# A change to a kernel

A Trainium2 kernel in raw Bass. Each change is traced through the code before it is run; then its result is given, and at the end why.

## The inputs

From the reference program:

~~~python
D_MODEL = 1024
BATCH = 1
SEQ = 256
DEPTH = 2
HEAD_DIM = 64
A_HEADS = 8
A_KV = 2
B_HEADS = 8
B_KV = 2
C_HEADS = 16
D_FF = 2816
GRID_W = 64
Q_BLOCK = 128
WINDOW = 128
NA_KH = 8
NA_KW = 16
ROPE_THETA = 10000.0
EPS = 1e-6
EVEN_IN = (A_HEADS + 2 * A_KV + B_HEADS + 2 * B_KV) * HEAD_DIM
EVEN_OUT = (A_HEADS + B_HEADS) * HEAD_DIM
ODD_IN = 3 * C_HEADS * HEAD_DIM
ODD_OUT = C_HEADS * HEAD_DIM
NEG_INF = -1e30
DEPTH_2 = 1
N_META = 16
BLK = 128
META_BLK = BLK
MLA_HEADS = 6
MLA_Q_RANK = 256
MLA_KV_RANK = 128
MLA_NOPE = 64
MLA_ROPE = 32
MLA_V = 64
DIFF_HEADS = 4
DIFF_QK = 32
DIFF_V = 2 * DIFF_QK
SWA_HEADS = 6
SWA_KV_HEADS = 2
SWA_HD = 64
REL_BUCKETS = 32
REL_MAX_DIST = 128
N_BIAS_HEADS = DIFF_HEADS + SWA_HEADS
D_FF_2 = -(-(8 * D_MODEL) // (3 * 256)) * 256
NEG_INF_2 = -1e30
D_IN = sum(IN_WIDTHS)
IN_OFFSETS = tuple(sum(IN_WIDTHS[:i + 1]) for i in range(len(IN_WIDTHS) - 1))
D_MIX = MLA_HEADS * MLA_V + DIFF_HEADS * DIFF_V + SWA_HEADS * SWA_HD
def setup_inputs(seed=0):
    out = dict(first_inputs(seed))
    for name, value in second_inputs(seed + 1).items():
        if name != "x":
            out[name + "_2"] = value
    return out
def setup_inputs(seed=0):
    import zlib
    import numpy as np
    out = dict(_drawn_inputs(seed))
    spreads = {}
    factors = {'a_q_norm': 5.744,
     'a_k_norm': 6.304,
     'b_sink': 8.0,
     'c_rel_bias': 2.761,
     'attn_norm_2': 3.943,
     'mla_q_norm_2': 8.0,
     'mla_kv_norm_2': 8.0,
     'diff_lambda_2': 64.0,
     'diff_subln_2': 39.177,
     'swa_sinks_2': 43.236,
     'ffn_norm_2': 4.041,
     'final_norm_2': 8.119}
    for name, (base, spread) in spreads.items():
        noise = np.random.default_rng([zlib.crc32(name.encode()), seed]).standard_normal(out[name].shape)
        drawn = base * np.exp(spread * noise) if base else spread * noise
        out[name] = __import__('jax').numpy.asarray(drawn.astype(out[name].dtype))
    for name, factor in factors.items():
        out[name] = (out[name] * factor).astype(out[name].dtype)
    return out
~~~

## The kernel

This version passes the check below. Parts that the changes do not touch are left out, as marked.

~~~python
import math
from contextlib import ExitStack
import numpy as np
import concourse.bass as bass
from concourse import mybir
F32 = mybir.dt.float32
F32R = mybir.dt.float32r
ACT = mybir.ActivationFunctionType
ALU = mybir.AluOpType
AX = mybir.AxisListType
P = 128
D = 1024
SEQ = 256
TT = SEQ // P
KT = D // P
FF = 2816
FT = FF // P
RING = 6
BLK = 1024
# ... lines 20 to 22 left out
GRID_W = 64
ROWS = SEQ // GRID_W
KH, KW = 8, 16
META = 16
KEYS2 = SEQ + META
KEY_AT = (0, P + META)
META_AT = P
SEEN = (P + META, KEYS2)
# ... lines 31 to 33 left out
N_BIAS = 10
REACH = KEYS2 - 1
NB_DIST = REACH + SEQ + 1
# ... lines 37 to 54 left out
M_DK, M_DV, M_SK, M_SV, M_CKV, M_KR, M_KRR, M_TMP1, M_TMP2, M_V, M_SQ, M_ROT = (
    0, 256, 512, 640, 768, 896, 928, 1056, 1088, 1120, 1504, 1632)
MWORK = 2144
MROWS = 64
# ... lines 59 to 108 left out
def constants():
    parts = constant_parts()
# ... lines 111 to 160 left out
N_PB = 4
ALL_UNITS = EVEN_U + ODD_U + SECOND_U
SECOND_PAIRS = [SECOND_U[i:i + 2] for i in range(0, len(SECOND_U), 2)]
# ... lines 164 to 198 left out
def build(nc, a, out):
    ctx = ExitStack()
    with ctx:
        def sb(name, shape, dt=F32):
            return ctx.enter_context(nc.sbuf_tensor("sb_" + name, shape, dt))
        def sem(name):
            return ctx.enter_context(nc.semaphore(name))
        w_raw = sb("w_raw", [P, RING, BLK])
        w_hi = sb("w_hi", [P, RING, BLK], F32R)
# ... lines 208 to 237 left out
        dist_dram = nc.dram_tensor("dist_dram", [N_BIAS, 2, NB_DIST], F32, kind="Internal").ap()
        near_dram = nc.dram_tensor("near_dram", [16, GRID_W, 2 * ROWS - 1, GRID_W], F32, kind="Internal").ap()
        far_dram = nc.dram_tensor("far_dram", [N_BIAS, SEQ, KEYS2], F32, kind="Internal").ap()
        gu = ctx.enter_context(nc.psum_tensor("gu", [P, 2, 2, 512], F32))
# ... lines 242 to 304 left out
        k_gain, sub_gain = head_gain[:, 0:HD], head_gain[:, HD:2 * HD]
        loaded = [sem(f"loaded{i}") for i in range(RING)]
        gain_rows_loaded, gain_turned, gain_ready = sem("gain_rows_loaded"), sem("gain_turned"), sem("gain_ready")
# ... lines 308 to 314 stand in the diff
        row_squares = sem("row_squares")
        sums_added, sums_made, mean_ready = sem("sums_added"), sem("sums_made"), sem("mean_ready")
        last_squares, last_gained, low_ready, high_ready, low_stored = (
            sem("last_squares"), sem("last_gained"), sem("low_ready"), sem("high_ready"), sem("low_stored"))
        rows_made, rows_copied, x_scaled = sem("rows_made"), sem("rows_copied"), sem("x_scaled")
        k_turned, k_copied, chunk_ready = sem("k_turned"), sem("k_copied"), sem("chunk_ready")
        latent_scaled, rot_copied, diff_scaled, diff_turned = sem("latent_scaled"), sem("rot_copied"), sem("diff_scaled"), sem("diff_turned")
        rot_half, w_qb_loaded = sem("rot_half"), sem("w_qb_loaded")
        meta_squares, meta_rstd, meta_xn_ready, meta_turned = sem("meta_squares"), sem("meta_rstd"), sem("meta_xn_ready"), sem("meta_turned")
        meta_hi, meta_split, out_squares, out_rstd = sem("meta_hi"), sem("meta_split"), sem("out_squares"), sem("out_rstd")
        half_copied, gu_summed, tanh_done, gated_ready = sem("half_copied"), sem("gu_summed"), sem("tanh_done"), sem("gated_ready")
        hidden_ready, hidden_hi, hidden_split = sem("hidden_ready"), sem("hidden_hi"), sem("hidden_split")
        y_first, dve_step, y_bank = sem("y_first"), sem("dve_step"), sem("y_bank")
        proj_ready, head_sums, head_rstd, prep_done = sem("proj_ready"), sem("head_sums"), sem("head_rstd"), sem("prep_done")
        meta_ready, job_done, job_copied = sem("meta_ready"), sem("job_done"), sem("job_copied")
        meta_exchanged = sem("meta_exchanged")
        scores_ready, max_ready, exp_ready = sem("scores_ready"), sem("max_ready"), sem("exp_ready")
        probs_ready, probs_turned, probs_t_ready = sem("probs_ready"), sem("probs_turned"), sem("probs_t_ready")
        pv_done, out_hi, out_split = sem("pv_done"), sem("out_hi"), sem("out_split")
        last_gain_loaded = sem("last_gain_loaded")
        q_table_loaded, even_row_made, even_row_copied = sem("q_table_loaded"), sem("even_row_made"), sem("even_row_copied")
        raw_copied, swapped, q_half, q_ready = sem("raw_copied"), sem("swapped"), sem("q_half"), sem("q_ready")
        keys_squared = sem("keys_squared")
        qk_ready, odd_row_made, odd_row_copied = sem("qk_ready"), sem("odd_row_made"), sem("odd_row_copied")
        near_gathered, near_loaded, near_masked, near_stored = sem("near_gathered"), sem("near_loaded"), sem("near_masked"), sem("near_stored")
        lam_sums, lam_exp, dist_done, dist_ready = sem("lam_sums"), sem("lam_exp"), sem("dist_done"), sem("dist_ready")
        tables_ready, diff_hi, diff_split = sem("tables_ready"), sem("diff_hi"), sem("diff_split")
        row_made, row_copied, scaled = sem("row_made"), sem("row_copied"), sem("scaled")
        expanded, ident_loaded = sem("expanded"), sem("ident_loaded")
        diff_copied, latent_made = sem("diff_copied"), sem("latent_made")
        latent_copied, latent_loaded = sem("latent_copied"), sem("latent_loaded")
# ... lines 346 to 361 left out
        MIX = {
# ... lines 363 to 384 left out
        def _(sp):
# ... lines 386 to 390 left out
            def ffn_loads(n0, gate, up, down):
# ... lines 392 to 397 left out
                def rows(n, slot, f):
                    src = down[bass.ds(f * P, P), :].rearrange("p (k c) -> p k c", k=1)
# ... lines 400 to 402 left out
                first = 0
                if n0 == 0:
# ... lines 405 to 408 left out
                    first = 1
# ... lines 410 to 420 left out
            for step in PLAN:
                if step[0] == "ffn":
                    ffn_loads(FIRST[step[1]], *FFN_W[step[2]])
                if step[0] == "mix":
                    w_in, groups, w_out, _, _ = MIX[step[2]]
# ... lines 426 to 435 left out
                    if step[2] == "second":
# ... lines 437 to 448 left out
                        for h0, h1 in SWA_PAIRS:
                            if h1 - h0 == 1:
                                load(n, n % RING, w_in_v[:, :, IN2_SQ + HD * h0:IN2_SQ + HD * h0 + P], (KT, P))
                            else:
                                sp.wait_ge(lo_done, n - RING + 1)
                                dst = w_raw[:, n % RING, :].rearrange("p (k c) -> p k c", k=KT)
                                for i, h in enumerate((h0, h1)):
                                    c0 = IN2_SQ + HD * h
                                    sp.dma_start(dst[:, :, HD * i:HD * i + HD], w_in_v[:, :, c0:c0 + HD]).then_inc(loaded[n % RING], 16)
# ... lines 458 to 477 left out
        def _(pool):
# ... lines 479 to 483 left out
            def sum_inner_squares():
                acc = sq_acc[:, 1, :]
                pool.wait_ge(inner_squares, 2)
                chain(nc.gpsimd.tensor_tensor(acc, inner_sq[:, 0, :], inner_sq[:, 1, :], ALU.add))
                pool.wait_ge(inner_squares, 3)
                chain(nc.gpsimd.tensor_tensor(acc, acc, inner_sq[:, 2, :], ALU.add))
                pool.wait_ge(inner_squares, 4)
                chain(nc.gpsimd.tensor_tensor(acc, acc, inner_sq[:, 3, :], ALU.add))
                nc.gpsimd.tensor_tensor(acc[:, 0:SEQ], acc[:, 0:SEQ], acc[:, SEQ:2 * SEQ], ALU.add).then_inc(inner_added, 1)
            def power(dst, src, rows=P):
                return nc.gpsimd.tensor_tensor(dst, src, minus_half[0:rows, :].broadcast_to([rows, src.shape[1]]), ALU.pow)
# ... lines 495 to 500 stand in the diff
                    return
                if j == 7:
                    sum_inner_squares()
                pool.wait_ge(mean_ready, i)
                if j == 7:
# ... lines 506 to 510 left out
                    chain(nc.gpsimd.tensor_scalar(m7, m7, 1.0, EPS, ALU.mult, ALU.add))
# ... lines 512 to 515 left out
            def rows_rstd(done, count, rows, c, sem_out):
                pool.wait_ge(done, count)
                chain(nc.gpsimd.tensor_scalar(mean_sq[0:rows, c:c + 1], sq_sum[0:rows, c:c + 1], 1.0 / D, EPS, ALU.mult, ALU.add))
# ... lines 519 to 524 left out
            def scale_latents():
# ... lines 526 to 536 left out
                nc.gpsimd.tensor_scalar(v, v, hrstd[0:MROWS, 4:5], None, ALU.mult).then_inc(latent_scaled, 1)
# ... lines 538 to 562 left out
            def axial_keys():
# ... lines 564 to 567 left out
                parts = lambda z: z.rearrange("p (h a c) -> p h a c", h=2, a=2)
# ... lines 569 to 595 left out
            def expand_biases():
# ... lines 597 to 599 left out
                for at, key, n in ((KEY_AT[0], 0, P), (KEY_AT[1], P, P), (META_AT, -META, META)):
                    table_at = 0 if at == META_AT else NB_DIST
                    src = bass.AP(dist_dram.tensor, table_at + REACH + key, [[2 * NB_DIST, N_BIAS], [-1, SEQ], [1, n]])
                    pool.dma_start(far_dram[:, :, at:at + n], src).then_inc(expanded, 16)
            def near_table():
                pool.wait_ge(x_updated, 4 * INDEX[2] + 4)
                n_rows = 2 * ROWS - 1
                for r in range(n_rows):
                    src = bass.AP(a["c_rel_bias"].tensor, (KH - ROWS + r) * 31 + KW - 1, [[15 * 31, 16], [-1, GRID_W], [1, GRID_W]])
# ... lines 609 to 661 left out
            def load_biases(b0, n):
                pool.wait_ge(expanded, 16 * 3)
                pool.wait_ge(near_stored, 64)
                for b in range(b0, b0 + n):
                    if b >= N_BT:
                        pool.wait_ge(max_ready, LAST_OF_BIAS[b - N_BT] + 1)
                    for i in range(2):
                        if b < 16:
                            dst = bias_t[GRID_W * i:GRID_W * (i + 1), b % N_BT, :, 0:SEQ]
                            src = bass.AP(near_dram.tensor, (b * GRID_W * (2 * ROWS - 1) + ROWS - 1 - i) * GRID_W,
                                          [[(2 * ROWS - 1) * GRID_W, GRID_W], [-2 * GRID_W, TT], [1, SEQ]])
                        else:
                            dst = bias_t[:, b % N_BT, i, 0:SEEN[i]]
                            head = b - 16 if b < 16 + DIFF_H else DIFF_H + SWA_ORDER[b - 16 - DIFF_H]
                            src = far_dram[head, i * P:(i + 1) * P, 0:SEEN[i]]
# ... lines 677 to 719 left out
            chain(nc.gpsimd.tensor_scalar(mean_sq[:, c + 1:c + 2], last_means[:, 0:1], last_means[:, 1:2], EPS, ALU.add, ALU.add))
            power(rstd[:, c + 1:c + 2], mean_sq[:, c + 1:c + 2]).then_inc(out_rstd, 1)
        @block.scalar
        def _(act):
            def split_hi(n, slot, loads, w=BLK, first=False):
                act.wait_ge(loaded[slot], 16 * loads)
                if not first:
                    act.wait_ge(block_used, n - RING + 1)
                nc.scalar.activation(w_hi[:, slot, 0:w], w_raw[:, slot, 0:w], ACT.Copy).then_inc(hi_done, 1)
            def split_any(n):
                if n < BLOCKS:
                    split_hi(n, n % RING, loads_of(n), WIDTH_OF[n], n < RING)
            def norm(j):
                i, g = INDEX[j], GAIN_COL[j]
                if j == 0:
# ... lines 735 to 753 stand in the diff
                    act.wait_ge(gain_ready, 3)
                for b in range(4):
                    act.wait_ge(x_updated, 4 * i + b + 1)
                    for k in (2 * b, 2 * b + 1):
                        nc.scalar.activation(act_t[:, k, 0:SEQ], x[:, k, :], ACT.Copy, scale=gain_t[:, g + k:g + k + 1]).then_inc(h_hi, 1)
# ... lines 759 to 769 left out
            def meta_to_hi():
                act.wait_ge(meta_turned, 1)
                src = y[:, 2, 0:KT * META].rearrange("p (k c) -> p k c", k=KT)
                for d in range(2):
                    ins = nc.scalar.activation(meta_v[:, :, d, d, :], src, ACT.Copy)
                ins.then_inc(meta_hi, 1)
            def final_norm():
# ... lines 777 to 782 left out
                act.wait_ge(block_used, BLOCKS)
# ... lines 784 to 786 left out
                nc.scalar.activation(xn[:, 1, 0:512], xn[:, 1, 0:512], ACT.Copy, scale=rstd[:, c + 1:c + 2]).then_inc(low_ready, 1)
                act.wait_ge(low_ready, 1)
                act.dma_start(out[0, P:2 * P, 0:512], xn[:, 1, 0:512]).then_inc(low_stored, 16)
            def copy_half(n, b, w):
                act.wait_ge(block_used, n + 1)
                nc.scalar.activation(halves[:, b, w, :], gu[:, b, w, SEQ:2 * SEQ], ACT.Copy).then_inc(half_copied, 1)
# ... lines 793 to 795 left out
            def hidden_to_hi(tile, n_free, b, h=None):
                act.wait_ge(hidden_ready, tile + 1)
                if n_free is not None:
                    act.wait_ge(block_used, n_free + 1)
                nc.scalar.activation(hid_t[:, b if h is None else h, 0, :], hidden[:, b, :], ACT.Copy).then_inc(hidden_hi, 1)
# ... lines 801 to 820 left out
                        def split(c):
                            split_hi(base + c, (n0 + 3 * b + c) % RING, i + loads_of(n0 + 3 * b + c))
# ... lines 823 to 864 left out
            def copy_probs(un):
                act.wait_ge(probs_turned, un.t + 1)
                if un.u >= SECOND_U[0].u:
                    first = un if un.diff or un.t % 2 == 0 else ALL_UNITS[un.u - 1]
# ... lines 869 to 927 left out
            def exchange(c0, w, src):
                nc.scalar.activation(mwork[32:MROWS, c0:c0 + w], src[0:32, :], ACT.Copy)
                return nc.scalar.activation(mwork[0:32, c0:c0 + w], src[32:MROWS, :], ACT.Copy)
            def second_mix(n0):
                t0 = RSTD_COL[7]
                over_rms = [rstd[:, t0 + t:t0 + t + 1] for t in range(TT)]
                used = MIX["second"][4]
                def split(m):
                    split_any(n0 + AHEAD + m)
                for m in range(4):
                    split(m)
                act.wait_ge(block_used, n0 + 4)
                exchange(M_DK, 512, y[:, 1, :]).then_inc(meta_exchanged, 1)
                act.wait_ge(rstd_ready, INDEX[7] + 1)
                for t in range(TT):
                    ins = nc.scalar.activation(wcol(t, S_DK, 512), gu[:, 0, t, :], ACT.Copy, scale=over_rms[t])
                ins.then_inc(proj_ready, 1)
                split(4)
                act.wait_ge(rows_made, 1)
                nc.scalar.activation(row7, y[:, 0, 0:SEQ], ACT.Copy)
                nc.scalar.activation(row6, y[:, 0, SEQ:2 * SEQ], ACT.Copy).then_inc(rows_copied, 1)
                split(5)
                for c in range(2):
                    act.wait_ge(k_turned, c + 1)
                    nc.scalar.activation(kt[:, c, :], y[:, 2 + c, 0:KEYS2], ACT.Copy).then_inc(k_copied, 1)
# ... lines 953 to 956 left out
                for j, pair in enumerate(SECOND_PAIRS):
                    if j:
                        for un in SECOND_PAIRS[j - 1]:
                            if un.t is not None:
# ... lines 961 to 970 stand in the diff
                        act.wait_ge(block_used, n0 + 12)
                        exchange(M_SK, 256, gu[:, 0, 1, 0:256]).then_inc(meta_exchanged, 1)
                        for t in range(TT):
                            ins = nc.scalar.activation(wcol(t, S_SK, 256), gu[:, 1, 1, t * SEQ:(t + 1) * SEQ], ACT.Copy, scale=over_rms[t])
                        ins.then_inc(proj_ready, 1)
                    if j == 3:
                        act.wait_ge(k_turned, 3)
                        nc.scalar.activation(kt[:, 2, :], gu[:, 1, 1, 0:KEYS2], ACT.Copy).then_inc(k_copied, 1)
                    if j < 4:
                        split(8 + 2 * j)
                    for step in {4: (0, 1, 2), 5: (7, 8), 6: (10, 11, 12)}.get(j, ()):
# ... lines 982 to 988 left out
                    if j == 6:
                        for i in range(2):
                            act.wait_ge(diff_turned, i + 1)
                            nc.scalar.activation(out_pair("second", 3 + i)[:, 0:SEQ], y[:, diff_bank(i), 0:SEQ], ACT.Copy).then_inc(diff_hi, 1)
# ... lines 993 to 995 left out
                    if j == 1:
                        act.wait_ge(proj_ready, used + 2)
                        for c0, w, s0, to in ((S_CQ, 256, 0, q_latent), (S_CKV, P, 2, kv_latent)):
# ... lines 999 to 1005 stand in the diff
                        split(9 + 2 * j)
                    for step in {4: (3, 5), 5: (9,)}.get(j, ()):
                        latent_copy(step)
# ... lines 1009 to 1012 left out
            def even_mix(n0):
                t0 = RSTD_COL[1]
                over_rms = [rstd[:, t0 + t:t0 + t + 1] for t in range(TT)]
                split_any(n0 + AHEAD)
                meta_to_hi()
                split_any(n0 + AHEAD + 1)
                act.wait_ge(rstd_ready, INDEX[1] + 1)
                act.wait_ge(block_used, n0 + 2)
                for t in range(TT):
                    ins = nc.scalar.activation(wcol(t, 2 * P, 2 * P), gu[:, 1, 0, t * SEQ:(t + 1) * SEQ], ACT.Copy, scale=over_rms[t])
                ins.then_inc(proj_ready, 1)
                act.wait_ge(even_row_made, 1)
                nc.scalar.activation(row6, y[:, 0, 0:SEQ], ACT.Copy).then_inc(even_row_copied, 1)
                split_any(n0 + AHEAD + 2)
# ... lines 1027 to 1029 left out
                act.wait_ge(block_used, n0 + 4)
                for t in range(TT):
                    ins = nc.scalar.activation(wcol(t, 0, 2 * P), gu[:, 0, 0, t * SEQ:(t + 1) * SEQ], ACT.Copy, scale=over_rms[t])
                ins.then_inc(proj_ready, 1)
                def raw(c):
                    act.wait_ge(block_used, n0 + 4 + c + 1)
# ... lines 1036 to 1041 left out
                def split(c):
                    split_any(n0 + AHEAD + 4 + c)
                def keys(i):
# ... lines 1045 to 1047 left out
                    nc.scalar.activation(kt[:, at:at + 2, 0:SEQ], gu[:, 1, 1, :].rearrange("p (a c) -> p a c", a=2), ACT.Copy).then_inc(job_copied, 1)
                keys(0)
                raw(0)
                act.wait_ge(proj_ready, 2)
# ... lines 1052 to 1076 left out
            def mix(kind, n0):
# ... lines 1078 to 1083 left out
                _, groups, _, units, g0 = MIX[kind]
# ... lines 1085 to 1127 left out
        def _(dve):
# ... lines 1129 to 1133 left out
            def split_lo(n, slot, w=BLK):
                dve.wait_ge(hi_done, n + 1)
                nc.vector.tensor_tensor(w_lo[:, slot, 0:w], w_raw[:, slot, 0:w], w_hi[:, slot, 0:w].bitcast(F32),
                                        ALU.subtract).then_inc(lo_done, 1)
            def split_any(n):
                if n < BLOCKS:
                    split_lo(n, n % RING, WIDTH_OF[n])
            def gain_columns():
                dve.wait_ge(gain_turned, 1)
                nc.vector.tensor_copy(gain_t[:, 0:2 * KT], gu[:, 1, 1, 0:2 * KT]).then_inc(gain_ready, 1)
            def other_gains():
                dve.wait_ge(gain_turned, 2)
                nc.vector.tensor_copy(gain_t[:, 2 * KT:9 * KT], y[:, 3, 2 * KT:9 * KT]).then_inc(gain_ready, 1)
                dve.wait_ge(gain_ready, 2)
                g6, g7 = KT * GAIN_AT[6], KT * GAIN_AT[7]
                nc.vector.tensor_tensor(gain_t[:, 9 * KT:10 * KT], gain_t[:, g6:g6 + KT], gain_t[:, g7:g7 + KT], ALU.mult).then_inc(gain_ready, 1)
            def to_x(version, b, scale):
# ... lines 1151 to 1153 left out
                else:
                    if b < 3:
                        dve.wait_ge(y_bank, 3 * (version - 1) + b + 1)
                    else:
                        dve.wait_ge(block_used, BLOCKS_BEFORE[version])
                    src = mixed({2: "even", 5: "odd", 7: "second"}.get(version, "ffn"), b)
                    if version == 7 and b == 0:
                        dve.wait_ge(x_scaled, 2)
                    ins = nc.vector.scalar_tensor_tensor(out=x_bank(b), in0=src, scalar=scale, in1=x_bank(b), op0=ALU.mult, op1=ALU.add)
                ins.then_inc(x_updated, 1)
            def to_lo(j, b):
                i, g = INDEX[j], GAIN_COL[j]
                for k in (2 * b, 2 * b + 1):
                    dve.wait_ge(h_hi, 8 * i + k + 1)
# ... lines 1168 to 1186 stand in the diff
                to_lo(j, 0)
                to_x(i, 2, scale)
                to_lo(j, 1)
# ... lines 1190 to 1192 left out
            def add_squares(j):
                i, acc = INDEX[j], sq_acc[:, 0, :]
                dve.wait_ge(squares, 4 * i - 2)
                chain(nc.vector.tensor_tensor(acc, x_sq[:, 0, :], x_sq[:, 1, :], ALU.add))
                dve.wait_ge(squares, 4 * i - 1)
                chain(nc.vector.tensor_tensor(acc, acc, x_sq[:, 2, :], ALU.add))
                dve.wait_ge(squares, 4 * i)
                chain(nc.vector.tensor_tensor(acc, acc, x_sq[:, 3, :], ALU.add))
                nc.vector.tensor_tensor(acc[:, 0:SEQ], acc[:, 0:SEQ], acc[:, SEQ:2 * SEQ], ALU.add).then_inc(sums_added, 1)
            def mean_of(j):
                dve.wait_ge(sums_made, INDEX[j])
                c = RSTD_COL[j]
                if j == 7:
                    c6 = RSTD_COL[INNER]
                    nc.vector.tensor_scalar(mean_sq[:, c6:c6 + TT], y[:, 0, 0:TT], 1.0 / D, EPS, ALU.mult, ALU.add)
# ... lines 1208 to 1223 left out
            def meta_to_lo():
                dve.wait_ge(meta_hi, 1)
                src = y[:, 2, 0:KT * META].rearrange("p (k c) -> p k c", k=KT)
# ... lines 1227 to 1329 left out
                def split(i):
                    split_any(n0 + AHEAD + i)
# ... lines 1332 to 1393 left out
            def chunk_out(c, n0):
                dve.wait_ge(block_used, n0 + CHUNK_BLOCK[c] + 1)
                nc.vector.scalar_tensor_tensor(out=qt[:, c, :], in0=gu[:, CHUNK_BANK[c], 1, 0:SEQ], scalar=(DQK if c < 2 else HD) ** -0.5,
                                               in1=row7, op0=ALU.mult, op1=ALU.mult).then_inc(chunk_ready, 1)
            def turn_rot(i):
# ... lines 1399 to 1404 left out
                nc.vector.tensor_tensor(qt[0:rows, 8 + i, :], tmp[:, 0:SEQ], tmp[:, SEQ:], ALU.add).then_inc(rot_copied, 1)
            def copy_second_probs(j):
                first, un = SECOND_PAIRS[j]
# ... lines 1408 to 1410 left out
                dve.wait_ge(pv_done, first.t)
                nc.vector.tensor_copy(prob_t[:, un.t % 2, 0:2 * SEQ], y[:, turn_bank(un), :]).then_inc(probs_t_ready, 1)
            def second_mix(n0):
# ... lines 1414 to 1429 stand in the diff
                dve.wait_ge(rows_copied, 1)
                chunk_out(0, n0)
                split(4)
# ... lines 1433 to 1484 left out
            def scores(un):
# ... lines 1486 to 1492 left out
                src = gu[:, un.u % 2, 0, :]
# ... lines 1494 to 1606 left out
            def mix(kind, n0):
                _, groups, _, units, _ = MIX[kind]
# ... lines 1609 to 1629 left out
            for step in PLAN:
                if step[0] in ("ffn", "mix"):
                    next_n = FIRST[step[1] + (2 if step[0] == "mix" else 1)] + AHEAD if step[1] < 10 else BLOCKS
                if step[0] == "norm":
# ... lines 1634 to 1637 left out
                    if j == 0:
                        for n in range(2, AHEAD - 1):
                            split_lo(n, n)
                        for b in range(4):
                            to_x(0, b, scale)
                        split_lo(AHEAD - 1, AHEAD - 1)
                    else:
                        split_any(next_n - 2)
                    if j > 0 and j in MEANS_AT_ONCE:
                        mean_of(j)
                    if j > 0:
                        split_any(next_n - 1)
# ... lines 1650 to 1652 left out
                if step[0] == "mix":
                    mix(step[2], FIRST[step[1]])
                    scale = 1.0
# ... lines 1656 to 1664 stand in the diff
                pe.wait_ge(gain_rows_loaded, 16)
                nc.tensor.transpose(gu[:, 1, 1, 0:2 * KT], gain_rows[0:2 * KT, :], ident[0:2 * KT, 0:2 * KT]).then_inc(gain_turned, 1)
                pe.wait_ge(x_loaded, 16 * TT)
# ... lines 1668 to 1677 left out
            def column_sums(j):
                pe.wait_ge(sums_added, INDEX[j])
                if j == 7:
                    pe.wait_ge(inner_added, 1)
                for s in range(2 if j == 7 else 1):
                    for t in range(TT):
                        ins = nc.tensor.matmul(y[:, 0, s * TT + t:s * TT + t + 1], sq_acc[:, s, t * P:(t + 1) * P],
                                               ones[:, 0:1], start=True, stop=True)
                ins.then_inc(sums_made, 1)
            def first_tile(n, j):
                i = INDEX[j]
                for k in range(KT):
                    pe.wait_ge(h_split, 8 * i + k + 1)
                    for w in range(2):
                        s = (n + w) % RING
                        if k == 0:
                            pe.wait_ge(lo_done, n + w + 1)
                        cols = slice(k * P, (k + 1) * P)
                        parts = [(w_hi, 2 * SEQ), (w_lo, SEQ)]
                        if k == KT - 1:
                            parts.reverse()
                        for q, (part, width) in enumerate(parts):
                            ins = nc.tensor.matmul(gu[:, 0, w, 0:width], part[:, s, cols], act_t[:, k, 0:width],
                                                   start=(k == 0 and q == 0), stop=(k == KT - 1 and q == 1))
                        if k == KT - 1:
# ... lines 1703 to 1709 stand in the diff
                def low(w, ks):
                    pe.wait_ge(lo_done, w + 1)
                    for k in ks:
                        ins = nc.tensor.matmul(gu[:, 0, w, 0:SEQ], w_lo[:, w, k * P:(k + 1) * P], act_t[:, k, 0:SEQ], start=False, stop=(k == KT - 1))
# ... lines 1714 to 1726 stand in the diff
                    pe.wait_ge(lo_done, n + w + 1)
                    if not isinstance(tile, int) or tile >= 2:
                        pe.wait_ge(gu_summed, tile * 2 + (w - 3))
                    for k in range(KT):
# ... lines 1731 to 1733 left out
                        parts = [(w_hi, 2 * SEQ), (w_lo, SEQ)]
                        if k == KT - 1:
                            parts.reverse()
                        for i, (part, width) in enumerate(parts):
                            ins = nc.tensor.matmul(gu[:, b, w, 0:width], part[:, s, cols], act_t[:, k, 0:width],
                                                   start=(k == 0 and i == 0), stop=(k == KT - 1 and i == 1))
                    ins.then_inc(block_used, 1)
            def cols_block(n, slot, rhs_hi, rhs_lo, first):
                s = slot % RING
                pe.wait_ge(lo_done, n + 1)
                for b in range(4):
                    for c in range(2):
                        cols = slice((2 * b + c) * P, (2 * b + c + 1) * P)
                        for i, (part, rhs) in enumerate(((w_hi, rhs_hi), (w_hi, rhs_lo), (w_lo, rhs_hi))):
                            ins = nc.tensor.matmul(y[:, b, c * SEQ:(c + 1) * SEQ], part[:, s, cols], rhs,
                                                   start=(first and c == 0 and i == 0), stop=False, skip_group_check=True)
                ins.then_inc(block_used, 1)
# ... lines 1751 to 1757 left out
            def half_block(n, kind, at, banks):
# ... lines 1759 to 1761 left out
                pe.wait_ge(lo_done, n + at + 1)
# ... lines 1763 to 1768 left out
                if banks[-1] == 3:
                    ins.then_inc(block_used, 1)
# ... lines 1771 to 1826 left out
            def ffn(n0, tile0, j):
# ... lines 1828 to 1873 left out
                parts = [(hid_t[:, h, 0, :], hid_t[:, h, 1, :]) for h in (1, 0, 2)]
                done = lambda f: pe.wait_ge(hidden_split, tile0 + FT - 3 + f + 1)
# ... lines 1876 to 1879 left out
            def project(kind, n0, j):
                _, groups, _, _, g0 = MIX[kind]
                for g, (c0, w) in enumerate(groups):
                    if g >= 2:
                        pe.wait_ge(proj_ready, g0 + g - 1)
                    for q in range(4):
                        n = n0 + 4 * g + q
                        s = n % RING
                        pe.wait_ge(lo_done, n + 1)
# ... lines 1889 to 1898 left out
                        ins.then_inc(block_used, 1)
# ... lines 1900 to 1908 left out
            def second_rows(n0, first, blocks, w, tokens, metas, free=()):
# ... lines 1910 to 1912 left out
                for q in range(blocks):
                    n = n0 + first + q
                    s = n % RING
                    pe.wait_ge(lo_done, n + 1)
                    for kk in range(per):
                        k = per * q + kk
                        if first == 0:
                            pe.wait_ge(h_split, 8 * INDEX[7] + k + 1)
                        for t in range(TT):
                            hi = act_t[:, k, t * P:(t + 1) * P]
                            lo = act_t[:, k, SEQ + t * P:SEQ + (t + 1) * P]
                            dst, fresh = tokens[t]
# ... lines 1925 to 1932 stand in the diff
                        for dst, fresh, c0 in metas:
                            for i, part in enumerate((w_hi, w_lo)):
                                ins = nc.tensor.matmul(dst, both, part[:, s, kk * w + c0:kk * w + c0 + dst.shape[1]],
                                                       start=(fresh and k == 0 and i == 0), stop=(k == KT - 1 and i == 1), skip_group_check=True)
                    ins.then_inc(block_used, 1)
                    yield q
            def second_chunk(c, n0):
                n = n0 + CHUNK_BLOCK[c]
                s = n % RING
                pe.wait_ge(lo_done, n + 1)
                if c == 1:
                    pe.wait_ge(proj_ready, MIX["second"][4] + 1)
# ... lines 1945 to 1951 stand in the diff
                    cols = slice(k * P, (k + 1) * P)
                    hi, lo = act_t[:, k, 0:SEQ], act_t[:, k, SEQ:]
                    for i, (part, rhs) in enumerate(((w_hi, hi), (w_hi, lo), (w_lo, hi))):
                        ins = nc.tensor.matmul(gu[:, CHUNK_BANK[c], 1, 0:SEQ], part[:, s, cols], rhs,
                                               start=(k == 0 and i == 0), stop=(k == KT - 1 and i == 2))
                ins.then_inc(block_used, 1)
# ... lines 1958 to 1989 left out
            def second_turn(j):
# ... lines 1991 to 1996 left out
                for t in range(TT):
                    if units[0].diff:
                        src = prob[:, units[0].u % N_PB, t, META_AT:META_AT + META]
                        dst = y[0:META, 1 - turn_bank(units[0]), t * P:(t + 1) * P]
                    else:
                        both = meta_prob[:, META_PROB[units[0].u], :, :, :].rearrange("p h t c -> p (h t c)")
                        src = both[:, t * META:(t + 3) * META]
# ... lines 2004 to 2288 left out
            def second_mix(n0):
                used = MIX["second"][4]
                pe.wait_ge(meta_split, 1)
                for q in second_rows(n0, 0, 4, 512, [(gu[:, 0, t, :], True) for t in range(TT)], [(y[0:MROWS, 1, :], True, 0)]):
# ... lines 2293 to 2301 left out
                pe.wait_ge(proj_ready, used + 1)
                pe.wait_ge(meta_ready, 1)
                for c in range(2):
                    second_keys(y[:, 2 + c, :], S_DK + P * c, M_DK + P * c).then_inc(k_turned, 1)
                second_chunk(1, n0)
                second_scores(0)
# ... lines 2308 to 2314 stand in the diff
                        second_values(j - 1)
                    if j < 2:
                        next(latents)
                    if j == 2:
# ... lines 2319 to 2335 stand in the diff
                        next(latents)
                    if j == 1:
                        next(keys)
# ... lines 2339 to 2342 left out
                    for step in {4: (3, 4, 5), 5: (9,)}.get(j, ()):
# ... lines 2344 to 2364 left out
            def mix(kind, n0, j):
# ... lines 2366 to 2373 left out
                order = OUT_ORDER[kind]
                for i in range(KT - 2):
                    half_block(n, kind, i, (2, 3))
# ... lines 2377 to 2384 stand in the diff
                if step[0] == "ffn":
                    ffn(FIRST[step[1]], FT * step[2], j)
                if step[0] == "mix":
# ... lines 2388 to 2407 left out
~~~

## The check

Each version is built for the chip and then run in the instruction-level simulator with its race detector on. The run must end, and the outputs must be finite and agree with the reference within bounds. A version can fail by a data race, a semaphore race, a deadlock, NaN or inf, wrong values, a read of memory that it has not written, or a refusal by the build. The simulator fills memory that was never written with NaN and refuses most reads of bytes that still belong to an earlier tile.

## Change 1, to the kernel above

~~~diff
--- before.py
+++ after.py
@@ -308,7 +308,7 @@
         gains_loaded, ones_set = sem("gains_loaded"), sem("ones_set")
         bias_loaded = [sem(f"bias_loaded{i}") for i in range(N_BT)]
         x_loaded, consts_loaded, stored, dist_stored = sem("x_loaded"), sem("consts_loaded"), sem("stored"), sem("dist_stored")
-        hi_done, lo_done, block_used = sem("hi_done"), sem("lo_done"), sem("block_used")
+        hi_done, lo_done, block_used, half_hi = sem("hi_done"), sem("lo_done"), sem("block_used"), sem("half_hi")
         squares, pool_step, rstd_ready, xn_ready = sem("squares"), sem("pool_step"), sem("rstd_ready"), sem("xn_ready")
         x_turned, h_hi, h_split, x_updated = sem("x_turned"), sem("h_hi"), sem("h_split"), sem("x_updated")
         inner_squares, inner_added = sem("inner_squares"), sem("inner_added")
@@ -495,6 +495,8 @@
             def norm_rstd(j):
                 i, c = INDEX[j], RSTD_COL[j]
                 if j == 0:
+                    pool.wait_ge(loaded[0], 16)
+                    nc.gpsimd.tensor_copy(w_hi[:, 0, BLK // 2:BLK], w_raw[:, 0, BLK // 2:BLK]).then_inc(hi_done, 1)
                     pool.wait_ge(row_squares, TT)
                     chain(nc.gpsimd.tensor_scalar(mean_sq[:, c:c + TT], sq_sum[:, c:c + TT], 1.0 / D, EPS, ALU.mult, ALU.add))
                     power(rstd[:, c:c + TT], mean_sq[:, c:c + TT]).then_inc(rstd_ready, 1)
@@ -735,19 +737,25 @@
                     c = RSTD_COL[0]
                     def squares_of(t):
                         nc.scalar.activation(xn[:, t, :], x_rows[:, t, :], ACT.Square, accum_out=sq_sum[:, c + t:c + t + 1]).then_inc(row_squares, 1)
-                    act.wait_ge(x_loaded, 16 * TT)
-                    squares_of(0)
-                    act.wait_ge(gain_ready, 1)
-                    for b in range(4):
+                    def gained(b):
                         act.wait_ge(x_turned, b + 1)
                         for e in range(2):
                             k = 2 * b + e
                             nc.scalar.activation(act_t[:, k, 0:SEQ], y[:, b, e * SEQ:(e + 1) * SEQ], ACT.Copy, scale=gain_t[:, g + k:g + k + 1]).then_inc(h_hi, 1)
-                        if b in (1, 2):
-                            split_any(b - 1)
+                    act.wait_ge(gain_ready, 1)
+                    gained(0)
+                    act.wait_ge(loaded[0], 16)
+                    nc.scalar.activation(w_hi[:, 0, 0:BLK // 2], w_raw[:, 0, 0:BLK // 2], ACT.Copy).then_inc(half_hi, 1)
+                    gained(1)
+                    act.wait_ge(hi_done, 1)
+                    split_any(1)
+                    gained(2)
+                    gained(3)
                     for n in range(2, AHEAD - 1):
                         split_any(n)
-                    squares_of(1)
+                    act.wait_ge(x_loaded, 16 * TT)
+                    for t in range(TT):
+                        squares_of(t)
                     split_any(AHEAD - 1)
                     return
                 if j == 1:
@@ -961,10 +969,10 @@
                                 finish_unit(un)
                     if j == 1:
                         act.wait_ge(block_used, n0 + 10)
-                        exchange(M_CKV, 96, gu[:, 0, 1, 416:512])
+                        exchange(M_CKV, 96, gu[:, 0, 1, 416:512]).then_inc(meta_exchanged, 1)
                         exchange(M_CKV + 96, 64, gu[:, 1, 1, 416:480]).then_inc(meta_exchanged, 1)
-                        act.wait_ge(meta_ready, 2)
                         for t in range(TT):
+                            act.wait_ge(meta_ready, 2 + t)
                             ins = nc.scalar.activation(wcol(t, S_CQ, 416), gu[:, t, 1, 0:416], ACT.Copy, scale=over_rms[t])
                         ins.then_inc(proj_ready, 1)
                     if j == 2:
@@ -999,7 +1007,7 @@
                             for t in range(TT):
                                 ins = nc.scalar.activation(to[:, t * w:(t + 1) * w], wcol(t, c0, w), ACT.Square, accum_out=hsum[:, s0 + t:s0 + t + 1])
                             ins.then_inc(head_sums, 1)
-                        act.wait_ge(meta_ready, 2)
+                        act.wait_ge(meta_ready, 3)
                         nc.scalar.activation(mwork[0:MROWS, M_SQ:M_SQ + P], mwork[0:MROWS, M_CKV:M_CKV + P], ACT.Square,
                                              accum_out=hsum[0:MROWS, 4:5]).then_inc(head_sums, 1)
                     if j < 3:
@@ -1168,19 +1176,22 @@
                     nc.vector.scalar_tensor_tensor(out=act_t[:, k, SEQ:], in0=x[:, k, :], scalar=gain_t[:, g + k:g + k + 1],
                                                    in1=act_t[:, k, 0:SEQ].bitcast(F32), op0=ALU.mult, op1=ALU.subtract).then_inc(h_split, 1)
             def opening_lo(b):
-                dve.wait_ge(h_hi, 2 * b + 2)
                 for e in range(2):
                     k = 2 * b + e
+                    dve.wait_ge(h_hi, k + 1)
                     nc.vector.scalar_tensor_tensor(out=act_t[:, k, SEQ:], in0=y[:, b, e * SEQ:(e + 1) * SEQ],
                                                    scalar=gain_t[:, GAIN_COL[0] + k:GAIN_COL[0] + k + 1],
                                                    in1=act_t[:, k, 0:SEQ].bitcast(F32), op0=ALU.mult, op1=ALU.subtract).then_inc(h_split, 1)
             def boundary(j, scale):
                 i = INDEX[j]
                 if j == 0:
-                    for b in range(4):
-                        opening_lo(b)
-                        if b in (1, 2):
-                            split_lo(b - 1, b - 1)
+                    opening_lo(0)
+                    opening_lo(1)
+                    dve.wait_ge(half_hi, 1)
+                    split_lo(0, 0)
+                    opening_lo(2)
+                    opening_lo(3)
+                    split_lo(1, 1)
                     return
                 to_x(i, 0, scale)
                 to_x(i, 1, scale)
@@ -1414,16 +1425,15 @@
                 def split(m):
                     split_any(n0 + AHEAD + m)
                 def add_metas(i):
-                    dve.wait_ge(meta_exchanged, i + 1)
-                    parts = [[(M_DK, 512, y[:, 1, :])], [(M_CKV, 96, gu[:, 0, 1, 416:512]), (M_CKV + 96, 64, gu[:, 1, 1, 416:480])],
-                             [(M_SK, 256, gu[:, 0, 1, 0:256])]][i]
-                    for c0, w, src in parts:
+                    parts = [[(1, M_DK, 512, y[:, 1, :])], [(2, M_CKV, 96, gu[:, 0, 1, 416:512]), (3, M_CKV + 96, 64, gu[:, 1, 1, 416:480])],
+                             [(4, M_SK, 256, gu[:, 0, 1, 0:256])]][i]
+                    for done, c0, w, src in parts:
+                        dve.wait_ge(meta_exchanged, done)
                         z = mwork[0:MROWS, c0:c0 + w]
-                        ins = nc.vector.tensor_tensor(z, src[0:MROWS, :], z, ALU.add)
-                    ins.then_inc(meta_ready, 1)
-                for m in range(2):
-                    split(m)
+                        nc.vector.tensor_tensor(z, src[0:MROWS, :], z, ALU.add).then_inc(meta_ready, 1)
+                split(0)
                 mean_of(7)
+                split(1)
                 split(2)
                 add_metas(0)
                 split(3)
@@ -1656,9 +1666,8 @@
             final_norm()
         @block.tensor
         def _(pe):
-            def busy_start():
-                pe.wait_ge(ones_set, 1)
-                for _ in range(10):
+            def busy(n):
+                for _ in range(n):
                     nc.tensor.matmul(gu[:, 1, 0, 0:P], ones, ones, start=True, stop=True)
             def first_transposes():
                 pe.wait_ge(ident_loaded, 16)
@@ -1703,7 +1712,10 @@
                             ins.then_inc(block_used, 1)
             def opening_tile():
                 def high(w, ks):
-                    pe.wait_ge(hi_done, w + 1)
+                    if w == 0 and ks[0] == 0:
+                        pe.wait_ge(half_hi, 1)
+                    else:
+                        pe.wait_ge(hi_done, w + 1)
                     for k in ks:
                         pe.wait_ge(h_split, k + 1)
                         nc.tensor.matmul(gu[:, 0, w, :], w_hi[:, w, k * P:(k + 1) * P], act_t[:, k, :], start=(k == 0), stop=False)
@@ -1714,13 +1726,12 @@
                     if k == KT - 1:
                         ins.then_inc(block_used, 1)
                 high(0, range(0, 4))
+                high(1, range(0, 4))
                 low(0, range(0, 4))
-                high(0, range(4, 6))
-                high(1, range(0, 6))
-                low(1, range(0, 6))
-                for w in range(2):
-                    high(w, range(6, KT))
-                    low(w, range(4 if w == 0 else 6, KT))
+                high(0, range(4, KT))
+                high(1, range(4, KT))
+                low(0, range(4, KT))
+                low(1, range(0, KT))
             def gate_up(n, slot, tile, b, between=None, at=0):
                 for w in range(2):
                     s = (slot + w) % RING
@@ -1925,8 +1936,8 @@
                             for i, (lhs, part) in enumerate(((hi, w_hi), (hi, w_lo), (lo, w_hi))):
                                 ins = nc.tensor.matmul(dst, lhs, part[:, s, kk * w:(kk + 1) * w],
                                                        start=(fresh and k == 0 and i == 0), stop=(k == KT - 1 and i == 2), skip_group_check=True)
-                    if first == 0 and q == 3:
-                        column_sums(7)
+                        if first == 0 and k == KT - 2:
+                            column_sums(7)
                     for kk in range(per):
                         k = per * q + kk
                         both = meta_t[:, k * 4 * META:k * 4 * META + MROWS]
@@ -1945,7 +1956,7 @@
                 if c == 2:
                     pe.wait_ge(proj_ready, MIX["second"][4] + 3)
                 if c == 3:
-                    pe.wait_ge(meta_ready, 3)
+                    pe.wait_ge(meta_ready, 4)
                 if c == 4:
                     pe.wait_ge(k_copied, 3)
                 for k in range(KT):
@@ -2308,7 +2319,7 @@
                 latents = second_rows(n0, 6, 4, 416, [(gu[:, t, 1, 0:416], True) for t in range(TT)],
                                       [(gu[0:MROWS, 0, 1, 416:512], False, 256), (gu[0:MROWS, 1, 1, 416:480], False, 352)], [(chunk_ready, 2)])
                 keys = second_rows(n0, 10, 2, 256, [(gu[:, 1, 1, t * SEQ:(t + 1) * SEQ], t == 0) for t in range(TT)],
-                                   [(gu[0:MROWS, 0, 1, 0:256], True, 0)], [(proj_ready, used + 2), (meta_ready, 2)])
+                                   [(gu[0:MROWS, 0, 1, 0:256], True, 0)], [(proj_ready, used + 2), (meta_ready, 3)])
                 next(latents)
                 for j in range(len(SECOND_PAIRS)):
                     if j:
@@ -2319,17 +2330,17 @@
                         next(keys)
                     if j == 3:
                         pe.wait_ge(proj_ready, used + 3)
-                        pe.wait_ge(meta_ready, 3)
+                        pe.wait_ge(meta_ready, 4)
                         pe.wait_ge(chunk_ready, 3)
                         second_keys(gu[:, 1, 1, :], S_SK, M_SK).then_inc(k_turned, 1)
                         second_chunk(3, n0)
-                    for step in {4: (0, 1, 2), 5: (6, 7), 6: (10, 11)}.get(j, ()):
+                    for step in {4: (0, 1), 5: (6, 7), 6: (10, 11)}.get(j, ()):
                         latent(step)
                     if j == 7:
                         half_block(n0 + IN2_BLOCKS, "second", 2, (0, 1))
                     if j + 1 < len(SECOND_PAIRS):
                         second_scores(j + 1)
-                    for step in {5: (8,), 6: (12,)}.get(j, ()):
+                    for step in {4: (2,), 5: (8,), 6: (12,)}.get(j, ()):
                         latent(step)
                     second_turn(j)
                     if j == 0:
@@ -2377,8 +2388,10 @@
                 last = [out_pair(kind, k) for k in order[KT - 2:]]
                 last_cols(n + KT - 2, [(z[:, 0:SEQ], z[:, SEQ:]) for z in last],
                           [(f, b) for b in range(4) for f in range(2)], lambda f: out_ready(kind, KT - 2 + f), kind)
-            busy_start()
+            pe.wait_ge(ones_set, 1)
+            busy(14)
             first_transposes()
+            busy(1)
             for step in PLAN:
                 if step[0] == "norm":
                     j = step[1]
~~~

### Trace

1. Hunks in order.
   - Semaphore `half_hi` is added.
   - Pool `norm_rstd(0)` copies the upper half of `w_raw[:, 0]` into `w_hi[:, 0]` and increments `hi_done`.
   - ACT `norm(0)` is reordered. ACT now writes only the lower half of `w_hi` slot 0 (`half_hi`), and both `squares_of` calls move late.
   - ACT `second_mix` j==1: two `meta_exchanged` increments, and `meta_ready` waits of `2 + t`. The `M_SQ` wait becomes 3.
   - DVE `opening_lo` waits `h_hi` per half bank of `y`; `boundary(0)` is reordered.
   - DVE `add_metas` waits and increments per part; `mean_of(7)` moves ahead of `split(1)`.
   - PE `busy_start` becomes `busy(n)`.
   - PE `opening_tile` is reordered.
   - PE `column_sums(7)` moves one k-tile earlier.
   - PE waits on `meta_ready` move from 3 to 4 and from 2 to 3.
   - PE `latent` step 2 moves after `second_scores(5)`.
   - PE start becomes 14 busy matmuls, the transposes, then one more.

2. `hi_done`: can the new Pool increment be confused with an ACT one? Pool takes it to 1. ACT runs `act.wait_ge(hi_done, 1)` before `split_any(1)`, whose increment makes 2. Later blocks follow in ACT order. So from block 1 on value n+1 still means block n is split, value 1 means only the upper half of block 0, and the increments are ordered.

3. Slot 0, readers and overwriters. Lower half: PE `high(0, 0..3)` waits `half_hi` 1. Upper half: `high(0, 4..7)` waits `hi_done` 1. DVE waits `half_hi` 1, then `split_lo(0, 0)` waits `hi_done` 1, so both halves exist before the full-width subtract. The reload of slot 0 waits `lo_done`, and DVE's `lo_done` follows both halves' readers, Pool and ACT. The later `w_hi` write waits `block_used`. The Pool operands are both SBUF, so the PSUM prohibition is not touched. `loaded[0]` at 16 equals one DMA; the opening load lines are left out, and the count is not contradicted by anything printed.

4. Does the opening deadlock? ACT: `gained(0)`, half split, `gained(1)`, wait on Pool's copy, block 1, `gained(2)`, `gained(3)`. Pool's copy precedes its wait on `row_squares`, so ACT's late squares do not block it. DVE: `opening_lo(0)`, `opening_lo(1)`, `split_lo(0)`, then banks 2 and 3, then `split_lo(1)`. PE `high(0, 0..3)` needs `h_split` 4, available from the first two DVE calls. `low(0, 0..3)` needs `lo_done` 1, before which DVE waits on nothing from PE's tile. No cycle.

5. `opening_tile` coverage. Block 0: high 0–3, low 0–3, high 4–7, low 4–7. Block 1: high 0–3, high 4–7, low 0–7. Each product appears once. Start is at high k=0; stop and `block_used` at low k=7, block 0 before block 1. The two groups sit in different banks, `gu[:, 0, 0]` and `gu[:, 0, 1]`. Correct.

6. `opening_lo` and bank ownership. Old code: `dve.wait_ge(h_hi, 2 * b + 2)` before either element. New code: `dve.wait_ge(h_hi, k + 1)` with k = 2b + e.
   - b=0, e=0: DVE waits `h_hi` 1 and reads `y[:, 0, 0:256]`. ACT's first `gained(0)` activation makes `h_hi` 1; its second then reads `y[:, 0, 256:512]`. Data dependence is satisfied: `act_t[:, 0, 0:SEQ]` is written.
   - Is there an order between the DVE read and ACT's second read? ACT waits only for `x_turned` 1 and `gain_ready`. DVE waits only for `h_hi` 1. Nothing orders them.
   - Same bank? `y[:, b, :]` holds 512 fp32 per partition, as in `y[:, 1, :]` used for the 512-wide metas. That is 2048 bytes, one bank, and `gu` and `y` use four such each. Both halves of `y[:, b]` are one bank, and all 128 partitions are used.
   - The Trainium skill's PSUM page says ScalarE and VectorE touching one bank and quadrant together raise the collision, with reads against reads included and disjoint columns no protection.
   - b=1: DVE starts on `h_hi` 3 while ACT's fourth activation reads the other half of bank 1. b=3: `h_hi` 7 against the eighth. DVE may lag in a later bank, but for bank 0 it is idle apart from the gain copy, which precedes ACT's start, so overlap is direct.

7. Could another wait separate them? The gain wait came before both. `half_hi` is ACT's after `gained(0)` and DVE waits on it only after `opening_lo(1)`. No line closes step 6.

8. `add_metas` under the same rule. DVE reads bank `gu[:, 0, 1]` at `meta_exchanged` 2 while ACT's second exchange reads `gu[:, 1, 1]`: different banks. ACT then reads `gu[:, 0, 1]` at `meta_ready` 2, and `gu[:, 1, 1]` at 3. Each bank is handed over whole. Counts are 1; 2, 3; 4, and the shifted waits 3 and 4 match. In j==2 ACT reads `gu[:, 1, 1]` while DVE uses `gu[:, 0, 1]`. Clean.

9. `column_sums(7)`: 512-wide blocks hold two k-tiles, so k == 6 is the first of q=3. It writes `y[:, 0, 0:4]`, apart from the open groups in `gu` and `y[:, 1]`. DVE's earlier `mean_of(7)` needs PE to reach block n0+3, whose `lo_done` does not depend on `split(1)` so long as `AHEAD` is at least 3; `split_lo(AHEAD - 1, ...)` after a loop from 2 agrees with that.

10. Latent step 2 after `second_scores(5)`: ACT's j==4 copies 0, 1, 2 lie ahead of its later work. The wait inside `second_scores` is left out. At j==5 the sequence has the same form (PE step 8 after scores, ACT copy 8 early), so no cycle shows in the printed lines.

11. Busy matmuls write `gu[:, 1, 0]`; the gain transpose uses `gu[:, 1, 1]`. Later users start fresh groups in PE order. No reader of the junk.

12. Weighing: the semaphore renumbering, split halves and reorderings hold. The remaining fault is step 6: ACT and DVE read one `y` bank with nothing between them, from the first bank of the opening. It is met at the very start. The uncertainty is whether the detector counts read against read. The code's hand-over of whole banks in step 8, where ACT waits on `meta_ready` before reading disjoint columns of a bank, fits a rule that does. The forecast is a PSUM bank conflict.

Verdict before the run: it fails with a data race (chance of passing: 22 in 100).

### Result

The version failed with a data race.

~~~text
PsumBankConflict: PSUM bank conflict (core 0): DVE READ(y) and the earlier Activation READ(y) both use PSUM bank 4, partitions 0-31, and nothing orders them: the earlier instruction is Activation instruction #10 and engine DVE is only synchronized with Activation instructions through #9.
Prior Instruction I-952 : ACT Activation out=[dt.float32r@sb_act_t_set+512:[[4096, 128], [1, 256]]] in=[dt.float32@y_set+256:[[2048, 128], [1, 256]], 0, dt.float32@sb_gain_t_set+1:[[80, 128], [1, 1]], 0] func=ActivationFunctionType.Copy  update:S[h_hi]++1
Current Instruction I-2551 : DVE TensorScalarPtr wait:S[h_hi]>=1 out=[dt.float32r@sb_act_t_set+256:[[4096, 128], [1, 256]]] in=[dt.float32@y_set:[[2048, 128], [1, 256]], dt.float32@sb_gain_t_set:[[80, 128], [1, 1]], dt.float32@sb_act_t_set:[[4096, 128], [1, 256]]] op0=AluOpType.mult reverse0=False op1=AluOpType.subtract reverse1=False apply_transpose=False is_tensor_scalar_addr=False is_scalar_tensor_tensor=True is_tensor_tensor_scan=False negate_second_output=False  update:S[h_split]++1
~~~

## Trying a fix

Step 6 found it: I-952 is ACT's second `gained(0)` read, instruction #10, and I-2551 is DVE's read after `h_hi>=1`, synchronized only through #9. Bank 4 is `y[:, 0]`. The repair must order DVE after both ACT reads of each bank.

~~~diff
--- before.py
+++ after.py
@@ -1177,7 +1177,7 @@
                                                    in1=act_t[:, k, 0:SEQ].bitcast(F32), op0=ALU.mult, op1=ALU.subtract).then_inc(h_split, 1)
             def opening_lo(b):
+                dve.wait_ge(h_hi, 2 * b + 2)
                 for e in range(2):
                     k = 2 * b + e
-                    dve.wait_ge(h_hi, k + 1)
                     nc.vector.scalar_tensor_tensor(out=act_t[:, k, SEQ:], in0=y[:, b, e * SEQ:(e + 1) * SEQ],
                                                    scalar=gain_t[:, GAIN_COL[0] + k:GAIN_COL[0] + k + 1],
~~~

Waiting for `h_hi` at `2 * b + 2` puts both ACT reads of bank b before DVE's first, and ACT then moves to another bank. No increment changes, and ACT never waits on DVE in the opening, so no cycle arises. The residual risk is a fault hidden so far: Pool's copy into `w_hi`, the late squares, or the moved `column_sums(7)` and latent step against left-out lines. The printed orders hold, so passing is likely. Chance of passing: 84 in 100.

The patched version passed the check.

The run confirms that ordering DVE behind both ACT copies of a bank removes the conflict; the patched version was not run on a chip. The patch cures the fault and gives up only the change's overlap of DVE with ACT's second copy. The forecast's "ACT never waits on DVE in the opening" is false: ACT waits on `gain_ready`, which DVE increments in `gain_columns`. The call of `gain_columns` is left out of the print; if it stood after `opening_lo(0)`, ACT and DVE would wait for each other, and the run that passed shows no such cycle. The try's "must order DVE after both ACT reads" is too strict: making ACT's second read wait for DVE's first read, and DVE's second read wait for ACT's second, would order the bank too.

## Why change 1 failed

The deciding rule, that two engines may not use one PSUM bank and quadrant unordered, reads against reads included, is in the Trainium skill's PSUM page. Before the change one wait for both copies of the bank, ahead of DVE's first read, protected these lines.

On a chip. A chip would be harmed if the two reads overlap: the PSUM page measured the collision error on ScalarE-read with VectorE-read even at disjoint columns, and colliding readers mostly get wrong data. The overlap of this pair on a chip is not run.

The trace in hindsight. The forecast before the first run was right, and step 6 decided it. The result settles the doubt in step 12: the check counts read against read.

Steps 8 and 9 hold. Step 9's "writes `y[:, 0, 0:4]`, apart from the open groups in `gu` and `y[:, 1]`" is right, since `s * TT + t` runs from 0 to 3. Step 10's "the wait inside `second_scores` is left out" and step 3's `loaded[0]` count rest on omitted lines; the patched version keeps those lines and passed, which settles them for the simulator. Step 1's "both `squares_of` calls move late" is false: `squares_of(1)` already stood just before `split_any(AHEAD - 1)`, and only `squares_of(0)` moves there. The verdict does not rest on it.

To carry over. When a semaphore wait between two of TensorE, ScalarE and VectorE is loosened from a whole PSUM bank to one element range, check whether the other engine still has an unordered access, even a read of other columns, in that bank and quadrant.
